# A change to a kernel

A Trainium2 kernel in raw Bass. Each change is traced through the code before it is run; then its result is given, and at the end why.

## The inputs

From the reference program:

~~~python
D_MODEL = 1024
BATCH = 1
SEQ = 2048
DEPTH = 1
D_MIX = D_MODEL
DN_WIDTH = D_MIX // 2
DN_HEADS = 4
DN_HEAD_DIM = DN_WIDTH // DN_HEADS
DN_CONV = 4
DN_CHUNK = 64
CF_WIDTH = D_MIX - DN_WIDTH
CF_KERNEL = 31
IN_COLS = 4 * DN_WIDTH + 2 * DN_HEADS + 2 * CF_WIDTH
N_GROUPS = 8
EXPERTS_PER_GROUP = 8
N_EXPERTS = N_GROUPS * EXPERTS_PER_GROUP
TOP_K = 2
D_EXPERT = D_MODEL // 2
MOE_BLOCK = 128
EPS = 1e-6
N_MOD = 6
kernel_name = "hybrid_deltanet_conformer_hmoe_block"
F32 = jnp.float32
_drawn_inputs = setup_inputs
def setup_inputs(seed: int = 0) -> dict:
    key = jax.random.key(seed)
    ks = jax.random.split(key, 32)
    L, D = DEPTH, D_MODEL
    nrm = lambda k, shape, s: jax.random.normal(k, shape, F32) * s
    gain = lambda k, shape: 1.0 + 0.02 * jax.random.normal(k, shape, F32)
    dt = jnp.exp(jax.random.uniform(ks[7], (L, DN_HEADS), F32) * (math.log(0.1) - math.log(1e-3)) + math.log(1e-3))
    return {
        "x": nrm(ks[0], (BATCH, SEQ, D), 1.0),
        "c": nrm(ks[1], (BATCH, D), 1.0),
        "w_ada": nrm(ks[2], (L, D, N_MOD * D), 0.5 * D ** -0.5),
        "b_ada": nrm(ks[3], (L, N_MOD * D), 0.02),
        "norm_pre_mix": gain(ks[4], (L, D)),
        "norm_post_mix": gain(ks[5], (L, D)),
        "w_in": nrm(ks[6], (L, D, IN_COLS), D ** -0.5),
        "dn_conv_w": nrm(ks[8], (L, DN_CONV, 3 * DN_WIDTH), DN_CONV ** -0.5),
        "dn_a_log": jnp.log(jax.random.uniform(ks[9], (L, DN_HEADS), F32, 1.0, 16.0)),
        "dn_dt_bias": dt + jnp.log(-jnp.expm1(-dt)),
        "dn_norm_w": gain(ks[10], (L, DN_HEAD_DIM)),
        "cf_pw1_b": nrm(ks[11], (L, 2 * CF_WIDTH), 0.02),
        "cf_dw_w": nrm(ks[12], (L, CF_KERNEL, CF_WIDTH), CF_KERNEL ** -0.5),
        "cf_dw_b": nrm(ks[13], (L, CF_WIDTH), 0.02),
        "cf_ln_w": gain(ks[14], (L, CF_WIDTH)),
        "cf_ln_b": nrm(ks[15], (L, CF_WIDTH), 0.02),
        "w_out": nrm(ks[16], (L, D_MIX, D), D_MIX ** -0.5),
        "norm_pre_ffn": gain(ks[17], (L, D)),
        "norm_post_ffn": gain(ks[18], (L, D)),
        "w_router_group": nrm(ks[19], (L, D, N_GROUPS), D ** -0.5),
        "b_router_group": nrm(ks[20], (L, N_GROUPS), 0.01),
        "w_router_expert": nrm(ks[21], (L, D, N_EXPERTS), D ** -0.5),
        "b_router_expert": nrm(ks[22], (L, N_EXPERTS), 0.01),
        "w_gate": nrm(ks[23], (L, N_EXPERTS, D, D_EXPERT), D ** -0.5),
        "w_up": nrm(ks[24], (L, N_EXPERTS, D, D_EXPERT), D ** -0.5),
        "w_down": nrm(ks[25], (L, N_EXPERTS, D_EXPERT, D), D_EXPERT ** -0.5),
    }
def setup_inputs(seed=0):
    import zlib
    import numpy as np
    out = dict(_drawn_inputs(seed))
    spreads = {}
    factors = {'cf_ln_b': 2.693, 'norm_post_ffn': 8.0, 'b_router_expert': 2.887}
    for name, (base, spread) in spreads.items():
        noise = np.random.default_rng([zlib.crc32(name.encode()), seed]).standard_normal(out[name].shape)
        drawn = base * np.exp(spread * noise) if base else spread * noise
        out[name] = __import__('jax').numpy.asarray(drawn.astype(out[name].dtype))
    for name, factor in factors.items():
        out[name] = (out[name] * factor).astype(out[name].dtype)
    return out
~~~

## The kernel

This version passes the check below. Parts that the changes do not touch are left out, as marked.

~~~python
from contextlib import ExitStack
import numpy as np
import concourse.bass as bass
from concourse import mybir
from concourse.alu_op_type import AluOpType as ALU
P = 128
SEQ, D = 2048, 1024
NCH = SEQ // P
KD = D // P
HEADS, HD = 4, 128
DNW = HEADS * HD
CFW = D - DNW
# ... lines 13 to 19 left out
NE = NG * EPG
# ... lines 21 to 26 left out
PAIRS = NE // 2
STEPS = 2 * SEQ // HB + PAIRS
# ... lines 29 to 52 left out
def build_setup(nc, ctx, t, dram):
    with ExitStack() as own:
        def sb(name, shape, dt=F32):
            return own.enter_context(nc.sbuf_tensor(name, shape, dt))
        def sem(name):
            return t.ctx.enter_context(nc.semaphore(name))
# ... lines 59 to 64 left out
        pa = [own.enter_context(nc.psum_tensor(f"ada_ps{s}", [P, 512], F32)) for s in range(2)]
        pt = [own.enter_context(nc.psum_tensor(f"modT_ps{s}", [P, KD, P], F32)) for s in range(2)]
        params_in, rows_in, w_in_loaded = sem("params_in"), sem("rows_in"), sem("w_in_loaded")
        wa_in = [sem("wa_in0"), sem("wa_in1")]
        c_silu, c_spread, ada_ps, ada_added = sem("c_silu"), sem("c_spread"), sem("ada_ps"), sem("ada_added")
        modT_ps, modT_read, tail, decay_exp = sem("modT_ps"), sem("modT_read"), sem("setup_tail"), sem("decay_exp")
        g2_out = sem("g2_out")
        NA = 6 * D // 512
        COLS = (0, 1, 3, 4)
        block = own.enter_context(nc.Block())
# ... lines 75 to 106 left out
        def _(pe):
# ... lines 108 to 116 left out
            for q, m in enumerate(COLS):
# ... lines 118 to 151 left out
def build_mixer(nc, t, dram):
    sems = []
    with ExitStack() as own:
        def sb(name, shape, dt=F32):
            return own.enter_context(nc.sbuf_tensor(name, shape, dt))
        def sem(name):
            sems.append(nc.alloc_semaphore(name))
            return sems[-1]
# ... lines 160 to 195 left out
        def ps(name, shape):
            return own.enter_context(nc.psum_tensor(name, shape, F32))
# ... lines 198 to 204 left out
        (x_loaded, x_ss, x_var, x_rstd, xn_ready, xnT_ps, hT_ready) = map(sem, (
            "x_loaded", "x_ss", "x_var", "x_rstd", "xn_ready", "xnT_ps", "hT_ready"))
        (cfa_ps, cfb_ps, q_ps, k_ps, v_ps, z_ps, ba_ps) = map(sem, (
            "cfa_ps", "cfb_ps", "q_ps", "k_ps", "v_ps", "z_ps", "ba_ps"))
        (cfa_evac, cfb_evac, q_evac, k_evac, v_evac, z_evac) = map(sem, (
            "cfa_evac", "cfb_evac", "q_evac", "k_evac", "v_evac", "z_evac"))
        halo_dn, halo_cf, glu_done, cf_tap, dn_tap, z_ready = map(sem, (
            "halo_dn", "halo_cf", "glu_done", "cf_tap", "dn_tap", "z_ready"))
        (ba_biased, ba_neg, ba_exp, ba_ln, beta_den, softplus, g_ready, gU_ready, dec_ps, gates_ps,
         dec_exp, gates_exp, EU_ready, nbe_ready) = map(sem, (
            "ba_biased", "ba_neg", "ba_exp", "ba_ln", "beta_den", "softplus", "g_ready", "gU_ready",
            "dec_ps", "gates_ps", "dec_exp", "gates_exp", "EU_ready", "nbe_ready"))
        (qkv_act, qk_sq, kv_ps, ssq_ps, ssn_ready, rqk_ready, khat_ready, bv_ready, kw_ready, kdec_ready,
         khatT_ps, khatT_ready, kk_ps, attn_ps, KT_ready, attnT_ready) = map(sem, (
# ... lines 219 to 221 left out
        mask_done, p1_ps, p_ready, tp_ps, t_ready, pn_ps, n_ready = map(sem, (
            "mask_done", "p1_ps", "p_ready", "tp_ps", "t_ready", "pn_ps", "n_ready"))
        (wT_ps, nwT_ready, oS_ps, vn_ps, vn_ready, oa_ps, dS_ps, S_decayed, S_ready, o_step, o_ss, o_rs,
         o_gated, oT_ps, oT_ready) = map(sem, (
            "wT_ps", "nwT_ready", "oS_ps", "vn_ps", "vn_ready", "oa_ps", "dS_ps", "S_decayed", "S_ready",
            "o_step", "o_ss", "o_rs", "o_gated", "oT_ps", "oT_ready"))
        (mean_ps, xc_ready, xc_sq, var_ps, lnr_var, lnr_ready, lnd_ready, lnr_ps, cfn_ready, cf_ready) = map(sem, (
            "mean_ps", "xc_ready", "xc_sq", "var_ps", "lnr_var", "lnr_ready", "lnd_ready", "lnr_ps", "cfn_ready",
            "cf_ready"))
        (xr_loaded, mix_ps, mix_ss, mix_var, mix_rstd, mix_normed, x1_ready, x1_ss, x1_var, x1_rstd,
         h2n_ready, x1_out, h2n_out, h2T_ps, h2T_ready, lg_ps, lg_ready, lg_out, pstep, consts_set) = map(sem, (
# ... lines 233 to 239 left out
        def chunk(ap, i):
            return ap[bass.ds(i, 1)].rearrange("o p d -> (o p) d")
        ITEMS = ((COL_CFA, 1, cfa_ps, v_evac, 0), (COL_CFB, 0, cfb_ps, z_evac, 0),
                 (0, 1, q_ps, cfa_evac, 1), (DNW, 0, k_ps, cfb_evac, 1), (2 * DNW, 1, v_ps, q_evac, 1))
        block = own.enter_context(nc.Block())
# ... lines 245 to 274 left out
        def _(pe):
# ... lines 276 to 282 left out
            def project(j, first, last):
                for g in range(first, last):
# ... lines 285 to 401 left out
            def project_out(i, first, last):
                if first:
# ... lines 404 to 407 left out
                for half in range(2):
                    for k in range(first, last):
                        mm = pe.matmul(wide[:, half * 512:(half + 1) * 512], mixT[:, k, :],
                                       t.wout[:, k, half * 512:(half + 1) * 512], start=(k == HEADS), stop=(k == HEADS - 1))
                if not first:
# ... lines 413 to 425 left out
            def turn(i, before, front, ahead):
# ... lines 427 to 438 left out
                if before:
# ... lines 440 to 443 left out
                for l in range(LEVELS):
# ... lines 445 to 452 left out
                    if before and l == 1:
# ... lines 454 to 478 left out
        def _(act):
# ... lines 480 to 568 left out
            def turn(i, before, front, ahead):
                j = i + 1
                if before:
# ... lines 572 to 577 left out
                if before:
# ... lines 579 to 622 left out
        def _(pool):
            def rsqrt_row(src, mid, dst, after, var, done, j):
# ... lines 625 to 627 left out
                pool.tensor_tensor(dst, mid, hp[:, 0:1], ALU.pow).then_inc(done, 1)
# ... lines 629 to 691 left out
            def turn(i, before, front, ahead):
                j = i + 1
                if before:
                    rsqrt_row(ss1, v1, rs1, mix_ss, mix_var, mix_rstd, i - 1)
                keys(i)
                if before:
# ... lines 698 to 725 left out
        def _(dve):
# ... lines 727 to 747 left out
            def cf_rounds(j, first, last):
                for r in range(first, last):
# ... lines 750 to 897 left out
            o2_ready, o_scaled = sem("o2_ready"), sem("o_scaled")
            def turn(i, before, front, ahead):
                j = i + 1
                keys(i)
                if front:
                    front_halo(j)
                if before:
                    post(i - 1)
                khats(i)
                ln_center(i)
                if before:
                    h2(i - 1)
                scores(i)
                ln_eps(i)
                for l in range(LEVELS):
                    r = 4 * (l - 1)
                    level_p(i, l)
                    if front and l > 0:
                        cf_rounds(j, r, r + 2)
                    level_t(i, l)
                    level_n(i, l)
                    if l == 0 and front:
                        front_glu(j)
                    if l == 1:
                        ln_scale(i)
                    if l == 2 and before:
                        logits(i - 1)
                    if front and 0 < l < LEVELS - 1:
                        cf_rounds(j, r + 2, r + 4)
                if ahead:
                    front_xn(i + 2)
                if front:
                    dn_conv(j, 0, q_evac)
                    dn_conv(j, 1, k_evac)
                output(i)
                if front:
                    dn_conv(j, 2, v_evac)
                gate(i)
                if front:
                    front_ba(j)
                    cf_rounds(j, 22, 26)
                    front_g(j)
                    cf_rounds(j, 26, CFT)
                    front_nbe(j)
            front_xn(0)
            front_halo(0)
            front_glu(0)
            cf_rounds(0, 0, CFT)
            dn_conv(0, 0, q_evac)
            dn_conv(0, 1, k_evac)
            dn_conv(0, 2, v_evac)
            front_xn(1)
            front_ba(0)
            front_g(0)
            front_nbe(0)
            turn(0, False, True, True)
            with dve.Fori(1, NCH - 2) as i:
                turn(i, True, True, True)
            turn(NCH - 2, True, True, False)
            turn(NCH - 1, True, False, False)
            post(NCH - 1)
            h2(NCH - 1)
# ... lines 960 to 968 stand in the diff
    return [sp.value_load(r.info[0:1, bass.ds(4 * i + 2 * u + side, 1)], min_val=0, max_val=NE - 1) for side in range(2)]
def build_routing(nc, r, t, dram):
    with ExitStack() as own:
        def sb(name, shape, dt=F32):
            return own.enter_context(nc.sbuf_tensor(name, shape, dt))
        def sem(name):
            return t.ctx.enter_context(nc.semaphore(name))
        lg = sb("lg_all", [P, NCH, NR])
        ids0 = sb("ids0", [P, NCH, 2], I32)
        io8 = sb("io8", [P, 2, NG])
        iop = sb("iop", [P, 1])
        gm, gs, m1, m2, ix, ew, dk = (sb(n, [P, NCH]) for n in ("gm", "gs", "m1", "m2", "ix", "ew", "dk"))
        ge, eq, ohg, sel, oh1, oh2, sel2 = (sb(n, [P, NCH, NG]) for n in ("ge", "eq", "ohg", "sel", "oh1", "oh2", "sel2"))
        M1, M2, MM, CC, V = (sb(n, [P, NCH, NG, EPG]) for n in ("M1", "M2", "MM", "CC", "V"))
        tot, keyrow, cmp_, perm, base_of, diag, base = (
            sb(n, [P, NE]) for n in ("tot", "keyrow", "cmp", "perm", "base_of", "base_diag", "base"))
        rkc = sb("rank_consts", [P, 2 * NE + 1])
        keycol, rankcol, nbcol, basecol = (sb(n, [P, 1]) for n in ("keycol", "rankcol", "nbcol", "basecol"))
        nbi = sb("nbi", [P, 1], I32)
        starts = sb("starts", [P, PAIRS + 1])
        di, rowi, stepi = (sb(n, [P, NCH], I32) for n in ("di", "rowi", "stepi"))
        dest = sb("dest", [P, NCH, 2], U32)
        fill = sb("fill", [P, STEPS + 2], U32)
        rk = own.enter_context(nc.psum_tensor("rank_ps", [P, NCH * NE], F32))
        ip = own.enter_context(nc.psum_tensor("info_ps", [P, 512], F32))
        cb = own.enter_context(nc.psum_tensor("count_ps", [P, 512], F32))
        cn, ccol, nbr, basr = cb[:, 0:NE], cb[0:NE, NE:NE + 1], cb[:, 2 * NE:3 * NE], cb[:, 3 * NE:4 * NE]
        loaded, step, shifted, gexp, need_e2, e2, m_ready, rank_ps, perm_ready, order_ps, diag_ready, base_ps = map(
            sem, ("route_in", "route_step", "group_shifted", "group_exp", "gap_ready", "gap_exp", "choices_ready",
                  "rank_ps", "perm_ready", "order_ps", "diag_ready", "base_ps"))
        filled, dest_ready, scattered, table_in = map(sem, ("filled", "dest_ready", "scattered", "table_in"))
        fill_set, info_ready, ready = sem("fill_set"), sem("info_ready"), sem("route_ready")
        block = own.enter_context(nc.Block())
        @block.sync
        def _(sp):
            sp.dma_start(lg[:], dram["lg"].rearrange("t p e -> p t e")).then_inc(loaded, 16)
            sp.dma_start(ids0[:], dram["ids"]).then_inc(loaded, 16)
            sp.dma_start(io8[:], dram["io8"]).then_inc(loaded, 16)
            sp.dma_start(iop[:], dram["iop"]).then_inc(loaded, 16)
            sp.dma_start(rkc[:], dram["rkc"]).then_inc(loaded, 16)
            sp.wait_ge(fill_set, 1)
# ... lines 1010 to 1016 stand in the diff
        @block.gpsimd
        def _(pool):
            pool.memset(fill[:], FREE_ROW).then_inc(fill_set, 1)
            pool.wait_ge(filled, 16)
            pool.wait_ge(dest_ready, 2)
            for n in range(NCH):
                for k in range(2):
                    pool.indirect_dma_start(
                        out=dram["table"], out_offset=bass.IndirectOffsetOnAxis(ap=dest[:, n, k:k + 1], axis=0),
                        in_=ids0[:, n, k:k + 1].bitcast(U32), in_offset=None).then_inc(scattered, 16)
            pool.wait_ge(scattered, 16 * 2 * NCH)
        @block.scalar
        def _(act):
            act.wait_ge(shifted, 1)
            act.activation(ge[:], ge[:], ACT.Exp).then_inc(gexp, 1)
            act.wait_ge(need_e2, 1)
            act.activation(ew[:], ew[:], ACT.Exp).then_inc(e2, 1)
        @block.tensor
        def _(pe):
            pe.wait_ge(m_ready, 1)
            mmv = MM[:].rearrange("p t g e -> p (t g e)")
            ccv = CC[:].rearrange("p t g e -> p (t g e)")
            pe.matmul(cn, t.cst[:, C_ONE, :], tot[:], start=True, stop=True)
            pe.matmul(ccol, tot[:], t.cst[:, C_ONE, 0:1], start=True, stop=True).then_inc(rank_ps, 1)
            for half in range(2):
                c = slice(half * 512, half * 512 + 512)
                pe.matmul(rk[:, c], t.cst[:, C_US, :], mmv[:, c], start=True, stop=False)
                mm = pe.matmul(rk[:, c], t.cst[:, C_ONE, :], ccv[:, c], start=False, stop=True)
            mm.then_inc(rank_ps, 1)
            pe.wait_ge(perm_ready, 1)
            pe.matmul(nbr, nbcol[0:NE, :].to_broadcast([NE, P]), perm[0:NE, :], start=True, stop=True)
            pe.matmul(ip[0:1, 0:NE], iop[0:NE, :], perm[0:NE, :], start=True, stop=True).then_inc(order_ps, 1)
            pe.wait_ge(diag_ready, 1)
            pe.matmul(basr, t.cst[0:NE, C_ONE, :], diag[0:NE, :], start=True, stop=True).then_inc(base_ps, 1)
        @block.vector
        def _(dve):
            count = [0]
            def then(ins):
                count[0] += 1
                ins.then_inc(step, 1)
                dve.wait_ge(step, count[0])
            def onehot(values, top, out):
                then(dve.tensor_tensor(eq[:], values, over_cols(top, NG), ALU.is_equal))
                then(dve.scalar_tensor_tensor(eq[:], eq[:], -64.0, over_heads(io8[:, 1, :], NCH), ALU.mult, ALU.add))
                then(dve.tensor_reduce(ix[:], eq[:], AXX, ALU.min))
                then(dve.tensor_tensor(out, over_heads(io8[:, 0, :], NCH), over_cols(ix[:], NG), ALU.is_equal))
            dve.wait_ge(loaded, 80)
            G = lg[:, :, 0:NG]
            E = lg[:, :, NG:NR].rearrange("p t (g e) -> p t g e", g=NG)
            then(dve.tensor_reduce(gm[:], G, AXX, ALU.max))
            dve.tensor_tensor(ge[:], G, over_cols(gm[:], NG), ALU.subtract).then_inc(shifted, 1)
            onehot(G, gm[:], ohg[:])
            ohg4 = ohg[:].unsqueeze(3).to_broadcast([P, NCH, NG, EPG])
            then(dve.tensor_tensor(V[:], E, ohg4, ALU.mult))
            then(dve.tensor_reduce(sel[:], V[:].rearrange("p t g e -> p t e g"), AXX, ALU.add))
            then(dve.tensor_reduce(m1[:], sel[:], AXX, ALU.max))
            onehot(sel[:], m1[:], oh1[:])
            then(dve.scalar_tensor_tensor(sel2[:], oh1[:], -1e30, sel[:], ALU.mult, ALU.add))
            then(dve.tensor_reduce(m2[:], sel2[:], AXX, ALU.max))
# ... lines 1076 to 1090 left out
            then(dve.tensor_copy(nbcol[0:NE, :], nbi[0:NE, :]))
            then(dve.tensor_scalar(cmp_[0:NE, :], keyrow[0:NE, :], keycol[0:NE, :], None, ALU.is_gt))
            then(dve.tensor_reduce(rankcol[0:NE, :], cmp_[0:NE, :], AXX, ALU.add))
            then(dve.memset(starts[:, 0:1], 0.0))
            dve.tensor_scalar(perm[0:NE, :], rkc[0:NE, NE:2 * NE], rankcol[0:NE, :], None,
                              ALU.is_equal).then_inc(perm_ready, 1)
            dve.wait_ge(order_ps, 1)
            dve.wait_ge(perm_ready, 1)
            then(dve.tensor_tensor_scan(starts[:, 1:], t.cst[:, C_ONE, 0:PAIRS], nbr.rearrange("p (r s) -> p s r", s=2)[:, 0, :],
                                        0.0, ALU.mult, ALU.add))
            dve.tensor_copy(r.info[0:1, 0:NE], ip[0:1, 0:NE]).then_inc(info_ready, 1)
            dve.tensor_copy(r.info[0:1, NE:], starts[0:1, :]).then_inc(info_ready, 1)
            bo = base_of[0:NE, :].rearrange("p (r s) -> p r s", s=2)
            for side in range(2):
                then(dve.tensor_scalar(bo[:, :, side], starts[0:NE, 0:PAIRS], float(HB), float(side * SIDE), ALU.mult,
                                       ALU.add))
            then(dve.tensor_tensor(base_of[0:NE, :], base_of[0:NE, :], perm[0:NE, :], ALU.mult))
            then(dve.tensor_reduce(basecol[0:NE, :], base_of[0:NE, :], AXX, ALU.add))
            dve.tensor_scalar(diag[0:NE, :], t.cst[0:NE, C_ID, 0:NE], basecol[0:NE, :], None,
                              ALU.mult).then_inc(diag_ready, 1)
            dve.wait_ge(base_ps, 1)
            then(dve.tensor_copy(base[:], basr))
            dve.wait_ge(rank_ps, 2)
            v3 = V[:].rearrange("p t g e -> p t (g e)")
            then(dve.tensor_tensor(v3, rk[:].rearrange("p (t e) -> p t e", t=NCH), over_heads(base[:], NCH), ALU.add))
            for k, M in enumerate((M1, M2)):
                then(dve.tensor_tensor(M[:], M[:], V[:], ALU.mult))
                then(dve.tensor_reduce(dk[:], M[:].rearrange("p t g e -> p t (g e)"), AXX, ALU.add))
                then(dve.tensor_copy(di[:], dk[:]))
                then(dve.tensor_scalar(rowi[:], di[:], HB - 1, None, ALU.bitwise_and))
                then(dve.tensor_scalar(stepi[:], di[:], SIDE - 1, None, ALU.bitwise_and))
                then(dve.tensor_scalar(stepi[:], stepi[:], 6, None, ALU.logical_shift_right))
                then(dve.tensor_scalar(di[:], di[:], 13, None, ALU.logical_shift_right))
                then(dve.scalar_tensor_tensor(rowi[:], di[:], float(HB), rowi[:], ALU.mult, ALU.add))
                dve.scalar_tensor_tensor(dest[:, :, k], rowi[:], float(STEPS + 2), stepi[:], ALU.mult,
                                         ALU.add).then_inc(dest_ready, 1)
                dve.wait_ge(dest_ready, k + 1)
            dve.wait_ge(gexp, 1)
            then(dve.tensor_reduce(gs[:], ge[:], AXX, ALU.add))
            dve.wait_ge(e2, 1)
            then(dve.scalar_tensor_tensor(gs[:], ew[:], 1.0, gs[:], ALU.add, ALU.mult))
            then(dve.reciprocal(r.wts[:, :, 0], gs[:]))
            then(dve.tensor_tensor(r.wts[:, :, 1], r.wts[:, :, 0], ew[:], ALU.mult))
            dve.wait_ge(info_ready, 2)
            dve.wait_ge(table_in, 16)
            dve.tensor_scalar(r.tok[:].bitcast(I32), r.ids[:].bitcast(I32), 1, None,
                              ALU.logical_shift_right).then_inc(ready, 1)
            dve.wait_ge(ready, 1)
def build_experts(nc, r, t, dram):
    with ExitStack() as own:
        def sb(name, shape, dt=F32):
            return own.enter_context(nc.sbuf_tensor(name, shape, dt))
        def sem(name):
            return t.ctx.enter_context(nc.semaphore(name))
        wdn = sb("wdn", [P, SLOTS, KE, D])
        xg, xT = sb("xg", [P, D]), sb("xT", [P, KD, P])
        hs, hT = sb("hid", [P, DE]), sb("hidT", [P, KE, P])
        y = sb("y", [P, D])
        gcol, scol = sb("gather_rows", [P, 1], U32), sb("scatter_rows", [P, 1], U32)
        gate, up = (own.enter_context(nc.psum_tensor(n, [P, DE], F32)) for n in ("gate_ps", "up_ps"))
        xp = [own.enter_context(nc.psum_tensor(f"xT{n}_ps", [P, 4, P], F32)) for n in range(2)]
        hp = own.enter_context(nc.psum_tensor("hidT_ps", [P, KE, P], F32))
        yp = [own.enter_context(nc.psum_tensor(f"y{n}_ps", [P, 512], F32)) for n in range(2)]
        dn_in = [sem(f"down_in{u}") for u in range(2)]
        (cleared, gcol_set, scol_set, x_in, y_out, xT_ps, xT_ready, gate_done, up_done, silu_done, hid_ready,
         hidT_done, hidT_ready, y0_done, y1_done, y0_ready, y1_ready) = map(sem, (
            "xg_cleared", "gather_rows_set", "scatter_rows_set", "x_in", "y_out", "xT_done", "xT_ready", "gate_done",
            "up_done", "silu_done", "hid_ready", "hidT_done", "hidT_ready", "y0_done", "y1_done", "y0_ready",
            "y1_ready"))
        y_done, y_ready = (y0_done, y1_done), (y0_ready, y1_ready)
        ident = t.cst[:, C_ID, :]
        sides = (slice(0, HB), slice(HB, P))
        def start_of(eng, pair):
            return eng.value_load(r.info[0:1, bass.ds(pair + NE, 1)], min_val=0, max_val=STEPS)
        def steps_of(eng):
            return eng.value_load(r.info[0:1, NE + PAIRS:NE + PAIRS + 1], min_val=2 * SEQ // P, max_val=STEPS)
        block = own.enter_context(nc.Block())
        @block.sync
        def _(sp):
# ... lines 1170 to 1191 stand in the diff
                load(i, 0)
                load(i, 1)
            for u in range(2):
                sp.wait_ge(r.gate_in[u], 32 * (PAIRS // 2))
                sp.wait_ge(r.up_in[u], 32 * (PAIRS // 2))
                sp.wait_ge(dn_in[u], 32 * (PAIRS // 2))
        @block.gpsimd
        def _(pool):
            steps = steps_of(pool)
            def gather(s):
                pool.wait_ge(x_in, 16 * s)
                pool.wait_ge(xT_ps, 2 * s)
                pool.tensor_copy(gcol[:], r.tok[:, bass.ds(s, 1)]).then_inc(gcol_set, 1)
                pool.wait_ge(gcol_set, s + 1)
                pool.wait_ge(cleared, 1)
                pool.indirect_dma_start(out=xg[:], out_offset=None, in_=dram["h2"],
                                        in_offset=bass.IndirectOffsetOnAxis(ap=gcol[:], axis=0),
                                        bounds_check=s + (SEQ - 1), oob_is_err=False).then_inc(x_in, 16)
            def scatter(s):
                pool.wait_ge(y_out, 16 * s)
                pool.tensor_copy(scol[:], r.ids[:, bass.ds(s, 1)]).then_inc(scol_set, 1)
                pool.wait_ge(scol_set, s + 1)
                pool.wait_ge(y0_ready, s + 1)
                pool.wait_ge(y1_ready, s + 1)
                pool.wait_ge(cleared, 1)
                pool.indirect_dma_start(out=dram["y"], out_offset=bass.IndirectOffsetOnAxis(ap=scol[:], axis=0),
                                        in_=y[:], in_offset=None,
                                        bounds_check=s + (2 * SEQ - 1), oob_is_err=False).then_inc(y_out, 16)
            pool.memset(xg[:], 0.0).then_inc(cleared, 1)
            pool.wait_ge(cleared, 1)
            gather(0)
            with pool.Fori(0, steps) as s:
                gather(s + 1)
                scatter(s)
            pool.wait_ge(x_in, 16 * (steps + 1))
            pool.wait_ge(y_out, 16 * steps)
        @block.tensor
        def _(pe):
            def x_transposes(s, half):
                if half == 0:
                    pe.wait_ge(x_in, 16 * (s + 1))
                    pe.wait_ge(xT_ready, s)
                xv = xg[:].rearrange("p (q k) -> p k q", k=KD)
                for k in range(4 * half, 4 * half + 4):
                    mm = pe.transpose(xp[half][:, k % 4, :], xv[:, k, :], ident)
                mm.then_inc(xT_ps, 1)
            def gate_up(s, u, m):
                out, before, done = ((gate, silu_done, gate_done), (up, hid_ready, up_done))[m]
                if m == 0:
                    pe.wait_ge(xT_ready, s + 1)
                pe.wait_ge(before, s)
                for k in range(KD):
                    for side in range(2):
                        mm = pe.matmul(out[sides[side], :], xT[:, k, sides[side]], r.wgu[:, 2 * u + side, m * KD + k, :],
                                       start=(k == 0), stop=(k == KD - 1))
                mm.then_inc(done, 1)
            def hid_transposes(s):
                pe.wait_ge(hid_ready, s + 1)
                pe.wait_ge(hidT_ready, s)
                hv = hs[:].rearrange("p (q k) -> p k q", k=KE)
                for k in range(KE):
                    mm = pe.transpose(hp[:, k, :], hv[:, k, :], ident)
                mm.then_inc(hidT_done, 1)
            def down(s, u, half):
                pe.wait_ge(hidT_ready, s + 1)
                pe.wait_ge(y_ready[half], s)
                for k in range(KE):
                    for side in range(2):
                        mm = pe.matmul(yp[half][sides[side], :], hT[:, k, sides[side]],
                                       wdn[:, 2 * u + side, k, half * 512:(half + 1) * 512],
                                       start=(k == 0), stop=(k == KE - 1))
                mm.then_inc(y_done[half], 1)
            x_transposes(0, 0)
            x_transposes(0, 1)
            with pe.Fori(0, PAIRS // 2) as i:
                for u in range(2):
                    first, end = start_of(pe, 2 * i + u), start_of(pe, 2 * i + u + 1)
                    with pe.Fori(first, end) as s:
                        pe.wait_ge(r.gate_in[u], 32 * (i + 1))
                        gate_up(s, u, 0)
                        pe.wait_ge(r.up_in[u], 32 * (i + 1))
                        gate_up(s, u, 1)
                        x_transposes(s + 1, 0)
                        hid_transposes(s)
                        x_transposes(s + 1, 1)
                        pe.wait_ge(dn_in[u], 32 * (i + 1))
                        down(s, u, 0)
                        down(s, u, 1)
        @block.scalar
        def _(act):
            steps = steps_of(act)
            def x_evac(s):
                act.wait_ge(xT_ps, 2 * (s + 1))
                act.wait_ge(up_done, s)
                for k in range(KD):
                    ins = act.activation(xT[:, k, :], xp[k // 4][:, k % 4, :], ACT.Identity,
                                         bias=t.B2[:, k:k + 1], scale=t.A2[:, k:k + 1])
                ins.then_inc(xT_ready, 1)
            def silu(s):
                act.wait_ge(gate_done, s + 1)
                act.wait_ge(hidT_done, s)
                act.activation(hs[:], gate[:], ACT.Silu).then_inc(silu_done, 1)
            def hid_evac(s):
                act.wait_ge(hidT_done, s + 1)
                act.wait_ge(y1_done, s)
                act.copy(hT[:], hp[:]).then_inc(hidT_ready, 1)
            x_evac(0)
            with act.Fori(0, steps) as s:
                silu(s)
                hid_evac(s)
                x_evac(s + 1)
        @block.vector
        def _(dve):
            steps = steps_of(dve)
            with dve.Fori(0, steps) as s:
                dve.wait_ge(up_done, s + 1)
                dve.wait_ge(silu_done, s + 1)
                dve.tensor_tensor(hs[:], hs[:], up[:], ALU.mult).then_inc(hid_ready, 1)
                for half in range(2):
                    dve.wait_ge(y_done[half], s + 1)
                    dve.wait_ge(y_out, 16 * s)
                    dve.tensor_copy(y[:, half * 512:(half + 1) * 512], yp[half][:]).then_inc(y_ready[half], 1)
def build_combine(nc, r, t, dram):
    with ExitStack() as own:
        def sb(name, shape, dt=F32):
            return own.enter_context(nc.sbuf_tensor(name, shape, dt))
        def sem(name):
            return t.ctx.enter_context(nc.semaphore(name))
        def two(make, name, *a):
            return [make(f"{name}{u}", *a) for u in range(2)]
        G2 = sb("G2", [P, D])
        yy, xx, oo = two(sb, "yy", [P, 2, D]), two(sb, "xx", [P, D]), two(sb, "oo", [P, D])
        junk = two(sb, "junk2_", [P, D], BF16)
        ss, var, rs = two(sb, "css", [P, 1]), two(sb, "cvar", [P, 1]), two(sb, "crs", [P, 1])
        hp = sb("half_pow2", [P, 2])
        g2_in, hp_set = sem("g2_in"), sem("half_pow_set")
        y_in, x_in, first, moe, ss_done, var_done, rs_done, scaled, added, stored = (two(sem, n) for n in (
            "cy_in", "cx_in", "first_weighted", "moe_ready", "c_ss", "c_var", "c_rstd", "c_scaled", "c_added", "c_stored"))
        yd = dram["y"].rearrange("(n p k) d -> n p k d", p=P, k=2)
        x1d = dram["x1"].rearrange("(n p) d -> n p d", p=P)
        od = dram["out"].rearrange("o (n p) d -> (o n) p d", p=P)
        TURNS = NCH // 2
        block = own.enter_context(nc.Block())
        @block.sync
        def _(sp):
            sp.dma_start(G2[:], dram["g2"].to_broadcast([P, D])).then_inc(g2_in, 16)
            with sp.Fori(0, TURNS) as i:
                for u in range(2):
                    sp.wait_ge(moe[u], i)
                    sp.dma_start(yy[u][:], yd[bass.ds(2 * i + u, 1)].rearrange("o p k d -> (o p) k d")).then_inc(y_in[u], 16)
                    sp.wait_ge(added[u], i)
                    sp.dma_start(xx[u][:], x1d[bass.ds(2 * i + u, 1)].rearrange("o p d -> (o p) d")).then_inc(x_in[u], 16)
        @block.scalar
        def _(act):
            with act.Fori(0, TURNS) as i:
                for u in range(2):
                    act.wait_ge(moe[u], i + 1)
                    act.activation(junk[u][:], oo[u][:], ACT.Square, accum_out=ss[u][:]).then_inc(ss_done[u], 1)
                for u in range(2):
                    act.wait_ge(added[u], i + 1)
                    act.dma_start(od[bass.ds(2 * i + u, 1)].rearrange("o p d -> (o p) d"), oo[u][:]).then_inc(stored[u], 16)
            for u in range(2):
                act.wait_ge(stored[u], 16 * TURNS)
        @block.gpsimd
        def _(pool):
            pool.memset(hp[:, 0:1], -0.5)
            pool.memset(hp[:, 1:2], D * EPS).then_inc(hp_set, 1)
            pool.wait_ge(hp_set, 1)
            with pool.Fori(0, TURNS) as i:
                for u in range(2):
                    pool.wait_ge(ss_done[u], i + 1)
                    pool.tensor_tensor(var[u][:], ss[u][:], hp[:, 1:2], ALU.add).then_inc(var_done[u], 1)
                    pool.wait_ge(var_done[u], i + 1)
                    pool.tensor_tensor(rs[u][:], var[u][:], hp[:, 0:1], ALU.pow).then_inc(rs_done[u], 1)
        @block.vector
        def _(dve):
            dve.wait_ge(g2_in, 16)
            with dve.Fori(0, TURNS) as i:
                for u in range(2):
                    w = r.wts[:, bass.ds(2 * i + u, 1), :].rearrange("p o k -> p (o k)")
                    dve.wait_ge(y_in[u], 16 * (i + 1))
                    dve.wait_ge(stored[u], 16 * i)
                    dve.tensor_scalar(oo[u][:], yy[u][:, 0, :], w[:, 0:1], None, ALU.mult).then_inc(first[u], 1)
                    dve.wait_ge(first[u], i + 1)
                    dve.scalar_tensor_tensor(oo[u][:], yy[u][:, 1, :], w[:, 1:2], oo[u][:], ALU.mult,
                                             ALU.add).then_inc(moe[u], 1)
                for u in range(2):
                    dve.wait_ge(rs_done[u], i + 1)
                    dve.scalar_tensor_tensor(oo[u][:], oo[u][:], rs[u][:], G2[:], ALU.mult, ALU.mult).then_inc(scaled[u], 1)
                    dve.wait_ge(scaled[u], i + 1)
                    dve.wait_ge(x_in[u], 16 * (i + 1))
                    dve.tensor_tensor(oo[u][:], oo[u][:], xx[u][:], ALU.add).then_inc(added[u], 1)
class Tiles:
    pass
def build(nc, dram):
    with ExitStack() as ctx:
        def sb(where, name, shape, dt=F32):
            return where.enter_context(nc.sbuf_tensor(name, shape, dt))
        t, r = Tiles(), Tiles()
        t.ctx = ctx
        t.cst = sb(ctx, "cst", [P, C_MATS, P])
        t.A2, t.B2 = sb(ctx, "A2", [P, KD]), sb(ctx, "B2", [P, KD])
        with ExitStack() as mix:
            t.A1, t.B1 = sb(mix, "A1", [P, KD]), sb(mix, "B1", [P, KD])
            t.chp = sb(mix, "chp", [P, CH_COLS])
            t.G1 = sb(mix, "G1", [P, D])
            t.dnn = sb(mix, "dnn", [P, HD])
            t.gaterow, t.babias = sb(mix, "gaterow", [P, 2 * HEADS]), sb(mix, "babias", [P, 2 * HEADS])
            t.nega, t.halfb = sb(mix, "nega", [P, HEADS]), sb(mix, "halfb", [P, 2 * CFG])
            t.rbias = sb(mix, "rbias", [P, NR])
            t.wr = sb(mix, "wr", [P, KD, NR])
            t.win, t.wout = sb(mix, "win", [P, KD, IN_COLS]), sb(mix, "wout", [P, KD, D])
            build_setup(nc, mix, t, dram)
            build_mixer(nc, t, dram)
        r.ids, r.tok = sb(ctx, "ids", [P, STEPS + 2], U32), sb(ctx, "tok", [P, STEPS + 2], U32)
        r.info = sb(ctx, "info", [1, NE + PAIRS + 1], I32)
        r.wts = sb(ctx, "wts", [P, NCH, 2])
        r.wgu = sb(ctx, "wgu", [P, SLOTS, 2 * KD, DE])
        r.gate_in, r.up_in = ([ctx.enter_context(nc.semaphore(f"{n}{u}")) for u in range(2)] for n in ("gate_in", "up_in"))
        build_routing(nc, r, t, dram)
        build_experts(nc, r, t, dram)
        build_combine(nc, r, t, dram)
def _constants():
    p, c = np.arange(P)[:, None], np.arange(P)[None, :]
    mats = [p == c, c >= p, c > p, c < p, np.ones((P, P))]
    mats += [(((p ^ c) >> n) == 1) & (c > p) for n in range(LEVELS)]
    cst = np.stack(mats, axis=1).astype(np.float32)
    pair = np.stack([np.arange(PAIRS // 2), PAIRS - 1 - np.arange(PAIRS // 2)], axis=1).reshape(-1)
    rank_at = (2 * pair[:, None] + np.arange(2)[None, :]).reshape(-1)
    rkc = np.concatenate([np.broadcast_to(NE - 1 - np.arange(NE), (P, NE)), np.broadcast_to(rank_at, (P, NE)),
                          NE - 1 - np.arange(P)[:, None]], axis=1).astype(np.float32)
    io8 = np.broadcast_to(np.stack([np.arange(8), np.arange(8) + 64]), (P, 2, 8)).astype(np.float32)
    iop = np.arange(P, dtype=np.float32)[:, None]
    tok = np.arange(NCH)[None, :] * P + np.arange(P)[:, None]
    ids = np.stack([2 * tok, 2 * tok + 1], axis=2).astype(np.int32)
    return {"cst": cst, "io8": io8, "iop": iop, "ids": ids, "rkc": rkc}
def kernel(**inputs):
    import concourse.bacc as _bacc
    from concourse.bass_utils import run_bass_kernel_spmd as _run
    a = {n: np.asarray(v) for n, v in inputs.items()}
    def cols(v):
        return np.swapaxes(v.reshape((-1, P) + v.shape[1:]), 0, 1)
    def flat(v):
        return np.ascontiguousarray(v).reshape(P, -1)
    chp = np.concatenate([
        flat(cols(a["c"][0])), flat(cols(a["norm_pre_mix"][0])), flat(a["norm_pre_ffn"][0].reshape(P, KD)),
        flat(cols(a["dn_conv_w"][0].T)), flat(cols(a["cf_pw1_b"][0])), flat(cols(a["cf_dw_w"][0].T)),
        flat(cols(a["cf_dw_b"][0])), flat(cols(a["cf_ln_w"][0])), flat(cols(a["cf_ln_b"][0]))], axis=1)
    rows = np.concatenate([a[n][0].reshape(-1) for n in (
        "b_ada", "norm_post_mix", "norm_post_ffn", "dn_norm_w", "dn_a_log", "dn_dt_bias",
        "b_router_group", "b_router_expert")])[None, :]
    w_r = np.concatenate([a["w_router_group"][0], a["w_router_expert"][0]], axis=1).reshape(P, KD, NR)
    feeds = {"x": a["x"][0], "chp": chp, "rows": rows, "w_ada": a["w_ada"][0], "w_in": cols(a["w_in"][0]),
             "w_out": cols(a["w_out"][0]), "w_r": w_r, "w_gate": a["w_gate"][0], "w_up": a["w_up"][0],
             "w_down": a["w_down"][0]}
    feeds.update(_constants())
    nc = _bacc.Bacc("TRN2", target_bir_lowering=False, num_devices=1, dynamic_dma_scratch_size=2048)
    arrays, dram = {}, {}
    for n, v in feeds.items():
        v = np.ascontiguousarray(v)
        arrays[f"in_{n}_dram"] = v
        dram[n] = nc.dram_tensor(f"in_{n}_dram", v.shape, mybir.dt.from_np(v.dtype), kind="ExternalInput").ap()
    for n, shape, dt in (("x1", (SEQ, D), F32), ("h2", (SEQ, D), F32), ("y", (2 * SEQ, D), F32),
                         ("lg", (NCH, P, NR), F32), ("g2", (1, D), F32), ("table", (P * (STEPS + 2), 1), U32)):
        dram[n] = nc.dram_tensor(f"{n}_dram", shape, dt, kind=SCRATCH).ap()
    dram["out"] = nc.dram_tensor("out_0_dram", (1, SEQ, D), F32, kind="ExternalOutput").ap()
    build(nc, dram)
    got = _run(nc, [arrays], core_ids=[0])
    return got.results[0]["out_0_dram"]
~~~

## The check

Each version is built for the chip and then run in the instruction-level simulator with its race detector on. The run must end, and the outputs must be finite and agree with the reference within bounds. A version can fail by a data race, a semaphore race, a deadlock, NaN or inf, wrong values, a read of memory that it has not written, or a refusal by the build. The simulator fills memory that was never written with NaN and refuses most reads of bytes that still belong to an earlier tile.

## Change 1, to the kernel above

~~~diff
--- before.py
+++ after.py
@@ -960,9 +960,11 @@
             logits(NCH - 1)
     nc.clear_and_free_semaphores(sems)
     nc.all_engine_barrier()
-def load_gate_up(sp, r, dram, experts, u):
+def load_gate_up(sp, r, dram, experts, u, half, whole):
     for m, (w, landed) in enumerate((("w_gate", r.gate_in), ("w_up", r.up_in))):
         for side in range(2):
+            if m:
+                sp.wait_ge(r.gate_in[u], whole if side else half)
             sp.dma_start(r.wgu[:, 2 * u + side, m * KD:(m + 1) * KD, :].rearrange("p k f -> p (k f)"),
                          dram[w][bass.ds(experts[side], 1)].rearrange("o (p k) f -> p (o k f)", p=P)).then_inc(landed[u], 16)
 def experts_of(sp, r, i, u):
@@ -1010,7 +1012,7 @@
             sp.dma_start(dram["table"].rearrange("(p b) o -> p (b o)", p=P), fill[:]).then_inc(filled, 16)
             sp.wait_ge(info_ready, 2)
             for u in range(2):
-                load_gate_up(sp, r, dram, experts_of(sp, r, 0, u), u)
+                load_gate_up(sp, r, dram, experts_of(sp, r, 0, u), u, 16, 32)
             sp.wait_ge(scattered, 16 * 2 * NCH)
             sp.dma_start(r.ids[:], dram["table"].rearrange("(p b) o -> p (b o)", p=P)).then_inc(table_in, 16)
             sp.wait_ge(table_in, 16)
@@ -1170,22 +1172,26 @@
             def load(i, u):
                 experts = experts_of(sp, r, i, u)
                 first = isinstance(i, int)
+                half, whole = 16, 32
                 if not first:
                     end = start_of(sp, 2 * i + u - 1)
-                    sp.reg_mul(pair_landed, i, 32)
-                    landed = sp.snap(pair_landed)
+                    sp.reg_mul(pair_landed[0], i, 32)
+                    sp.reg_add(pair_landed[1], pair_landed[0], 16)
+                    sp.reg_add(pair_landed[2], pair_landed[0], 32)
+                    landed, half, whole = (sp.snap(x) for x in pair_landed)
+                    sp.wait_ge(dn_in[1 - u], whole if u else landed)
                     sp.wait_ge(up_done, end)
                     sp.wait_ge(r.gate_in[u], landed)
                     sp.wait_ge(r.up_in[u], landed)
-                    load_gate_up(sp, r, dram, experts, u)
-                if not first:
+                    load_gate_up(sp, r, dram, experts, u, half, whole)
                     sp.wait_ge(y1_done, end)
                     sp.wait_ge(dn_in[u], landed)
                 for side in range(2):
+                    sp.wait_ge(r.up_in[u], whole if side else half)
                     sp.dma_start(wdn[:, 2 * u + side].rearrange("p k d -> p (k d)"),
                                  dram["w_down"][bass.ds(experts[side], 1)].rearrange(
                                      "o (p k) d -> p (o k d)", p=P)).then_inc(dn_in[u], 16)
-            pair_landed = sp.alloc_register("pair_landed")
+            pair_landed = [sp.alloc_register(f"pair_landed{n}") for n in range(3)]
             load(0, 0)
             load(0, 1)
             with sp.Fori(1, PAIRS // 2) as i:
~~~

### Trace

1. The hunks, in order.
 - `load_gate_up` gains `half` and `whole`. For `m == 1` it adds `sp.wait_ge(r.gate_in[u], whole if side else half)` before each up load. It touches `r.gate_in[u]` and the issue time of the DMAs into `r.wgu`.
 - The routing block passes `16, 32` for both `u`.
 - `load(i, u)`: `pair_landed` becomes three registers (32i, 32i+16, 32i+32). A wait on `dn_in[1 - u]` is added, and `load_gate_up` gets the two new values. The `y1_done` and `dn_in[u]` waits join the one `if not first` body. Each `wdn` load gets a wait on `r.up_in[u]`.
 - `pair_landed` is now a list of three allocated registers.

2. Names and values. `half, whole = 16, 32` is set before `if not first`, so `load(0, 0)` and `load(0, 1)` have both. For a loop turn, `sp.reg_mul(pair_landed[0], i, 32)` gives 32i and the two `reg_add` calls give 32i+16 and 32i+32. Each is snapped after its write. At i = 1 they are 32, 48 and 64; at i = 8 they are 256, 272 and 288; at the last turn, i = PAIRS // 2 - 1 = 15, they are 480, 496 and 512. Rewriting the registers for u = 1 is followed by a fresh `snap`, so no stale value is used. The list is bound before `load(0, 0)` is called. All of this sits on the sync engine and needs no SBUF space.

3. Can the regrouped conditionals drop a wait? The old code had `load_gate_up` and the two following waits under two `if not first` tests with nothing between them. The new body runs the same calls in the same order under one test. `wdn` side buffers are still overwritten only after `sp.wait_ge(y1_done, end)`, and `r.wgu` only after `sp.wait_ge(up_done, end)`. `end` is the start of pair 2i+u-1, which is the end of pair 2i+u-2, the last user of slot pair u. The buffer reuse is still covered.

4. Does the new `dn_in[1 - u]` wait ever ask for something not yet issued? For `load(1, 0)` it is `dn_in[1] >= 32`. `load(0, 1)` issued two `wdn` loads of 16 each, so 32 arrives. For `load(1, 1)` it is `dn_in[0] >= 64`: 32 from `load(0, 0)` and 32 from `load(1, 0)`, both issued before. At i = 15, u = 1 it asks 512 on `dn_in[0]`, which is 16 turns of 32. These are totals of everything issued on that semaphore so far, so only the complete set meets them.

5. Can the waits form a cycle? Every new wait is on a DMA that sync itself issued earlier. In `load_gate_up`, the gate loads of both sides are issued (m = 0) before the first up wait, so 32i+32 is reachable on `gate_in[u]`. Before the `wdn` loads both up loads have been issued, so `up_in[u]` reaches 32i+32. PE waits `32 * (i + 1)` on each, met by those same DMAs. In the routing block the waits delay the `table_in` load but do not depend on it. `info_ready` is already awaited there, and DVE's later `table_in` wait is not needed by any gate DMA. No cycle.

6. Which increments meet `half` on `gate_in[u]`? In the routing block, u = 0, the sequence on sync is:
 - gate side 0 into `r.wgu[:, 0, 0:KD, :]`, `then_inc(landed[u], 16)`;
 - gate side 1 into `r.wgu[:, 1, 0:KD, :]`, the same semaphore, +16;
 - then `sp.wait_ge(r.gate_in[0], 16)`.
 Nothing lies between the two gate DMAs, because the added wait is under `if m:`. Both are in flight when the wait for 16 begins, and the semaphore can end at 32. Is side 0's completion guaranteed to be the one that meets 16? The Trainium skill page on DMA says completion is not FIFO per issuing engine, and that two DMAs in flight sharing one semaphore can fill each other's count, since each of up to 16 engines posts its own +1. So 16 may come from side 0, from side 1, or from a mixture.

7. Is that ambiguity harmless because the wait guards no bytes? The next instruction is the up side 0 load into `r.wgu[:, 0, KD:2*KD, :]`, which neither gate load writes, and no reader uses the 16 as evidence that side 0's weights have landed. PE reads after `pe.wait_ge(r.gate_in[u], 32 * (i + 1))`, a full total. So data stays right for every order, and neither wrong values nor a data race on weights follows. The wait itself is still one that different increments can meet, which is a fault of its own kind under the check's race detection.

8. Does something order the pair after all? In a loop turn, `sp.wait_ge(r.gate_in[u], landed)` comes before both gate DMAs and settles the previous 32i only. At i = 1, u = 0: the base is 32, two DMAs are issued, and the wait for 48 can be met by either. At i = 15: the base is 480 and the wait is for 496, the same. No line separates side 0 from side 1 in the m = 0 round.

9. The `whole` wait, 32 or 32i+32, needs both DMAs of the pair and nothing later is issued on `gate_in[u]` before it, so it is met in one way only. It closes.

10. `up_in[u]` before `wdn` side 0. The up side 0 DMA is issued after `gate_in >= half` and up side 1 after `gate_in >= whole`. Does the wait for `whole` in between imply that up side 0 has landed? It speaks of `gate_in` only, so up side 0 may still be in flight when up side 1 starts. In `load(0, 0)` the wait is `sp.wait_ge(r.up_in[0], 16)` in the experts block. There an earlier `sp.wait_ge(table_in, 16)` concerns another semaphore. `sp.wait_ge(y1_done, end)` and `dn_in[u]` in a loop turn do not touch `up_in` either. So 32i+16 on `up_in[u]` has the same ambiguity in the loop, a second instance.

11. Contrast with the unchanged waits. `sp.wait_ge(r.gate_in[u], 32 * (PAIRS // 2))`, `dve.wait_ge(loaded, 80)` and `pool.wait_ge(scattered, 16 * 2 * NCH)` each ask for the sum of all increments issued. `gather` waits `x_in >= 16 * s` before issuing the next +16, so one is outstanding. The new `half` waits are the only printed DMA waits that stop in the middle of two unordered completions.

12. Weighing. Buffer reuse, deadlock, register values and operand legality close. The first fault met is in the routing block: `r.gate_in[0] >= 16` behind two unordered gate loads, present on every schedule, then the same for u = 1, the loop turns and `up_in`. The forecast is a semaphore race. The remaining doubt is whether the detector orders completions of two DMAs from one queue, in which case the version would pass, since no data depends on the partial count.

Verdict before the run: it fails with a semaphore race (chance of passing: 25 in 100).

### Result

The version failed with a semaphore race.

~~~text
SemaphoreRace: SP (I-4501) waits for semaphore $114 gate_in0 >= 16, which can be met by SP (I-4494) (incremented it to 16) and also by SP (I-4499) (incremented it to 32): on hardware the wait may pass after either.
~~~

## Trying a fix

Step 6 found this: SP I-4501 is the `half` wait for `gate_in0 >= 16`, while I-4494 and I-4499 are the gate loads of sides 0 and 1, reaching 16 and 32. Step 10's `up_in` wait repeats it. Both need `whole`, the total of the pair.

~~~diff
--- before.py
+++ after.py
@@ -965,5 +965,5 @@
         for side in range(2):
             if m:
-                sp.wait_ge(r.gate_in[u], whole if side else half)
+                sp.wait_ge(r.gate_in[u], whole)
             sp.dma_start(r.wgu[:, 2 * u + side, m * KD:(m + 1) * KD, :].rearrange("p k f -> p (k f)"),
                          dram[w][bass.ds(experts[side], 1)].rearrange("o (p k) f -> p (o k f)", p=P)).then_inc(landed[u], 16)
@@ -1188,5 +1188,5 @@
                     sp.wait_ge(dn_in[u], landed)
                 for side in range(2):
-                    sp.wait_ge(r.up_in[u], whole if side else half)
+                    sp.wait_ge(r.up_in[u], whole)
                     sp.dma_start(wdn[:, 2 * u + side].rearrange("p k d -> p (k d)"),
                                  dram["w_down"][bass.ds(experts[side], 1)].rearrange(
~~~

Each staging wait now counts both loads issued on its semaphore, and the next increments come only after that wait. Up loads still follow gate loads, and down loads follow up loads. All awaited DMAs are already issued, so no cycle arises. The remaining risk is in the loop turns, whose register-held totals and `dn_in[1 - u]` waits the first failure kept from running; their counts, 32i and 32i+32, come out as complete sums. Chance of passing: 90 in 100.

The patched version passed the check.

The run confirms that with both staging waits at `whole` the check passes, loop turns included; it was not run on a chip. The patch cures the race but adds more order than needed: up side 0 now also waits for gate side 1, and down side 0 for up side 1, so that overlap is given up and `half` is unused. "Both need `whole`" is too strong: one semaphore per side would serve too. No run tested either wait's patch alone.

## Why change 1 failed

The deciding rule is that, of DMAs in flight on one semaphore, an increment which a wait does not count must be ordered after the wait, or after the increments that it counted; otherwise the wait can be met by either. The Trainium skill's DMA page gives the chip's side of it: completion is not FIFO per issuing engine. Before the change these semaphores were awaited only for complete sums.

By the code a chip takes no wrong data: the half waits only pace later loads.

The trace in hindsight. Step 6 decided it, and it holds. Recounted against the code: 32, 48, 64 at i = 1; 256, 272, 288 at i = 8; 480, 496, 512 at i = 15, since PAIRS // 2 is 16. The result settles the doubt in step 12: the detector does not order the completions of these two gate loads from one queue. The second instance in step 10, `r.up_in[u]` at the half count, was not reported separately; the patched version waits there for `whole`. The value 16 for PAIRS // 2 rests on NG and EPG, which are set in left-out lines; 8 each agrees with N_GROUPS and EXPERTS_PER_GROUP of the reference program. The fault itself rests on printed lines only.

To carry over. When a change adds a DMA wait at a partial count, list every increment of that semaphore that the wait does not count. Each must be ordered after the wait, or after the increments that the wait counted; otherwise different increments can meet it, even if no data depends on it.
